# A change to a kernel

A Trainium2 kernel in Tile for eight cores. Each change is traced through the code before it is run; then its result is given, and at the end why.

## The inputs

From the reference program:

~~~python
D_MODEL = 2048
BATCH = 1
SEQ = 256
DEPTH = 1
CHUNK = 64
D_PLE = 256
FOX_HEAD_DIM = 64
FOX_WIDTH = D_MODEL // 2
FOX_HEADS = FOX_WIDTH // FOX_HEAD_DIM
Q_BLOCK = 128
SSD_HEAD_DIM = 64
SSD_WIDTH = D_MODEL // 2
SSD_HEADS = SSD_WIDTH // SSD_HEAD_DIM
SSD_GROUPS = 2
SSD_STATE = 128
SSD_CONV = 4
SSD_CONV_DIM = SSD_WIDTH + 2 * SSD_GROUPS * SSD_STATE
MIX_WIDTH = FOX_WIDTH + SSD_WIDTH
IN_SPLITS = [
    FOX_WIDTH,
    FOX_WIDTH,
    FOX_WIDTH,
    FOX_HEADS,
    SSD_WIDTH,
    SSD_GROUPS * SSD_STATE,
    SSD_GROUPS * SSD_STATE,
    SSD_WIDTH,
    SSD_HEADS,
]
IN_COLS = int(sum(IN_SPLITS))
D_FF = 5632
FFN_CONV = 3
EPS = 1e-6
kernel_name = "hybrid_fox_ssd_convffn_ple"
_drawn_inputs = setup_float32
def setup_float32(seed: int = 0) -> dict:
    key = jax.random.key(0)
    ks = jax.random.split(key, 24)
    f32 = jnp.float32
    def nrm(k, shape, scale):
        return jax.random.normal(k, shape, f32) * scale
    def gain(k, shape):
        return 1.0 + 0.05 * jax.random.normal(k, shape, f32)
    dt0 = jnp.exp(jax.random.uniform(ks[8], (DEPTH, SSD_HEADS), f32,
                                     np.log(1e-3).astype(np.float32), np.log(1e-1).astype(np.float32)))
    dt_bias = dt0 + jnp.log(-jnp.expm1(-dt0))
    return {
        "x": jax.random.normal(ks[0], (BATCH, SEQ, D_MODEL), f32),
        "p": jax.random.normal(ks[1], (DEPTH, BATCH, SEQ, D_PLE), f32),
        "mix_norm_w": gain(ks[2], (DEPTH, D_MODEL)),
        "w_in": nrm(ks[3], (DEPTH, D_MODEL, IN_COLS), D_MODEL ** -0.5),
        "fox_forget_bias": jax.random.uniform(ks[4], (DEPTH, FOX_HEADS), f32, 1.0, 4.0),
        "ssd_conv_w": nrm(ks[5], (DEPTH, SSD_CONV, SSD_CONV_DIM), SSD_CONV ** -0.5),
        "ssd_conv_b": nrm(ks[6], (DEPTH, SSD_CONV_DIM), 0.02),
        "ssd_dt_bias": dt_bias,
        "ssd_A_log": jnp.log(jax.random.uniform(ks[7], (DEPTH, SSD_HEADS), f32, 1.0, 16.0)),
        "ssd_D": gain(ks[9], (DEPTH, SSD_HEADS)),
        "ssd_norm_w": gain(ks[10], (DEPTH, SSD_WIDTH)),
        "w_out": nrm(ks[11], (DEPTH, MIX_WIDTH, D_MODEL), MIX_WIDTH ** -0.5),
        "ffn_norm_w": gain(ks[12], (DEPTH, D_MODEL)),
        "w_gate_up": nrm(ks[13], (DEPTH, D_MODEL, 2 * D_FF), D_MODEL ** -0.5),
        "ffn_conv_w": nrm(ks[14], (DEPTH, FFN_CONV, D_FF), FFN_CONV ** -0.5),
        "ffn_conv_b": nrm(ks[15], (DEPTH, D_FF), 0.02),
        "w_down": nrm(ks[16], (DEPTH, D_FF, D_MODEL), D_FF ** -0.5),
        "ple_norm_w": gain(ks[17], (DEPTH, D_MODEL)),
        "w_ple_gate": nrm(ks[18], (DEPTH, D_MODEL, D_MODEL), D_MODEL ** -0.5),
        "w_ple_proj": nrm(ks[19], (DEPTH, D_PLE, D_MODEL), D_PLE ** -0.5),
        "final_norm_w": gain(ks[20], (D_MODEL,)),
    }
def setup_float32(seed=0):
    import zlib
    import numpy as np
    out = dict(_drawn_inputs(seed))
    spreads = {}
    factors = {'ssd_conv_b': 3.428, 'ffn_conv_b': 6.964, 'ple_norm_w': 8.0}
    for name, (base, spread) in spreads.items():
        noise = np.random.default_rng([zlib.crc32(name.encode()), seed]).standard_normal(out[name].shape)
        drawn = base * np.exp(spread * noise) if base else spread * noise
        out[name] = __import__('jax').numpy.asarray(drawn.astype(out[name].dtype))
    for name, factor in factors.items():
        out[name] = (out[name] * factor).astype(out[name].dtype)
    return out
def setup_inputs():
    return {k: jnp.asarray(v).astype(jnp.bfloat16) for k, v in setup_float32(0).items()}
~~~

## The kernel

This version passes the check below.

~~~python
from contextlib import ExitStack
from concourse import mybir
import concourse.bass as bass
ALU = mybir.AluOpType
AF = mybir.ActivationFunctionType
AX = mybir.AxisListType
AXES = ("core_a", "core_b", "hbm")
EPS = 1e-6
NEG = -1e30
DEPTH = 5
CS = (0, 128, 384)
def input_shard_spec():
    return {
        "fox_forget_bias": (None, AXES),
        "ssd_dt_bias": (None, AXES),
        "ssd_A_log": (None, AXES),
        "ssd_D": (None, AXES),
        "ssd_norm_w": (None, AXES),
        "w_out": (None, None, AXES),
        "ffn_norm_w": (None, AXES),
        "ffn_conv_w": (None, None, AXES),
        "ffn_conv_b": (None, AXES),
        "w_down": (None, None, AXES),
        "ple_norm_w": (None, AXES),
        "w_ple_gate": (None, None, AXES),
        "w_ple_proj": (None, None, AXES),
        "final_norm_w": (AXES,),
    }
class VF:
    def __init__(self, f):
        self.f = f
        self.b = f[:].bitcast(mybir.dt.bfloat16)
    def __getitem__(self, i):
        return self.b[i]
def kernel(tc, ins, outs):
    nc = tc.nc
    bf = mybir.dt.bfloat16
    f32 = mybir.dt.float32
    out = outs[0]
    V, S, G, T = nc.vector, nc.scalar, nc.gpsimd, nc.tensor
    pid = nc.partition_id()
    grp = pid // 4
    groups = [list(range(8))]
    with tc.sbuf_pool(name="w", bufs=1) as W, tc.sbuf_pool(name="wk", bufs=2) as K2, \
            tc.sbuf_pool(name="wk1", bufs=1) as K1, \
            tc.psum_pool(name="mm", bufs=5) as PM, tc.psum_pool(name="mx", bufs=3) as PX, ExitStack() as es:
        E = es.enter_context(tc.sbuf_pool(name="early", bufs=1))
        win = ins["w_in"][0].rearrange("(k p) c -> p k c", p=128)
        xv = ins["x"][0].rearrange("(t p) d -> p t d", p=128)
        xt = E.tile([128, 2, 2048], bf, name="xt")
        nc.sync.dma_start(out=xt[:, 0, :], in_=xv[:, 0, :])
        pr = W.tile([16, 128], bf, name="pr")
        S.dma_start(out=pr[:], in_=ins["mix_norm_w"][0].rearrange("(a b) -> a b", b=128))
        wfd = E.tile([128, 16, 4], bf, name="wfd")
        def const(name, dt, base, fill, pattern, cm, op):
            c = W.tile([128, 128], dt, name=name)
            G.memset(c[:], base)
            G.affine_select(out=c[:], in_=c[:], pattern=pattern, compare_op=op, fill=fill, base=0,
                            channel_multiplier=cm)
            return c
        idb = const("idb", bf, 0.0, 1.0, [[-1, 128]], 1, ALU.not_equal)
        mhalf = W.tile([128, 1], f32, name="mhalf")
        G.memset(mhalf[:], -0.5)
        idf = const("idf", f32, 0.0, 1.0, [[-1, 128]], 1, ALU.not_equal)
        cbz = W.tile([128, 512], bf, name="cbz")
        V.memset(cbz[:], 0.0)
        on_h = W.tile([128, 128], bf, name="on_h")
        V.memset(on_h[:], 0.5)
        hp = W.tile([128, 4, 2], bf, name="hp")
        cvr = E.tile([4, 512], bf, name="cvr")
        pr2 = W.tile([5, 128], bf, name="pr2")
        fcr = E.tile([4, 768], bf, name="fcr")
        cw = ins["ssd_conv_w"][0]
        cb = ins["ssd_conv_b"]
        offs = {
            "xs": pid * 128 + 3088, "B": grp * 128 + 4112, "C": grp * 128 + 4368,
            "z": pid * 128 + 4624, "k": pid * 128 + 1024, "q": pid * 128, "v": pid * 128 + 2048,
        }
        wi = {}
        for n in ("xs", "B", "C", "z", "k", "q", "v"):
            wi[n] = E.tile([128, 16, 128], bf, name="wi_" + n)
            nc.sync.dma_start(out=wi[n][:], in_=win[:, :, bass.ds(offs[n], 128)])
            if n == "xs":
                nc.sync.dma_start(out=wfd[:, :, 0:2], in_=win[:, :, bass.ds(pid * 2 + 3072, 2)])
                nc.sync.dma_start(out=wfd[:, :, 2:4], in_=win[:, :, bass.ds(pid * 2 + 5648, 2)])
                for i, p in enumerate(("fox_forget_bias", "ssd_dt_bias")):
                    nc.sync.dma_start(out=hp[:, i, :], in_=ins[p][0].partition_broadcast(128))
            elif n == "B":
                for i, p in enumerate(("ssd_A_log", "ssd_D")):
                    nc.sync.dma_start(out=hp[:, 2 + i, :], in_=ins[p][0].partition_broadcast(128))
                for a, m, o in ((0, 128, pid * 128), (128, 384, grp * 128 + 1024)):
                    nc.sync.dma_start(out=cvr[:, a:a + m], in_=cw[:, bass.ds(o, m)])
            elif n == "C":
                for a, m, o in ((0, 128, pid * 128), (128, 384, grp * 128 + 1024)):
                    nc.sync.dma_start(out=cbz[0:1, a:a + m], in_=cb[:, bass.ds(o, m)])
                nc.sync.dma_start(out=pr2[4:5, :], in_=ins["ssd_norm_w"][0:1, :])
            elif n == "z":
                nc.sync.dma_start(out=pr2[0:2, :], in_=ins["ffn_norm_w"][0].rearrange("(a b) -> a b", b=128))
                nc.sync.dma_start(out=pr2[2:4, :], in_=ins["ple_norm_w"][0].rearrange("(a b) -> a b", b=128))
            elif n == "k":
                nc.sync.dma_start(out=fcr[0:3, 0:704], in_=ins["ffn_conv_w"][0])
                nc.sync.dma_start(out=fcr[3:4, 0:704], in_=ins["ffn_conv_b"][0:1, :])
        nc.sync.dma_start(out=xt[:, 1, :], in_=xv[:, 1, :])
        xo = W.tile([128, 2, 256], bf, name="xo")
        nc.sync.dma_start(out=xo[:], in_=xv[:, :, bass.ds(pid * 256, 256)])
        chain = []
        def wload(out, in_):
            d = nc.sync.dma_start(out=out, in_=in_)
            if len(chain) >= DEPTH:
                tc.add_manual_dep(d.ins, chain[-DEPTH].ins.name,
                                  mybir.DependencyInfo(mybir.DependencyClass.Sync, mybir.DependencyReason.DATA), reason="prefetch depth")
            chain.append(d)
        wo = W.tile([128, 16, 256], bf, name="wo")
        wov = ins["w_out"][0].rearrange("(k p) c -> p k c", p=128)
        for h in range(8):
            wload(wo[:, 2 * h:2 * h + 2, :], wov[:, 2 * h:2 * h + 2, :])
        wgu = W.tile([128, 16, 2, 704], bf, name="wgu")
        wguv = ins["w_gate_up"][0].rearrange("(k p) c -> p k c", p=128)
        for g in range(2):
            for c in range(16):
                wload(wgu[:, c, g, :], wguv[:, c, bass.ds(pid * 704 + g * 5632, 704)])
        wd = W.tile([128, 8, 6, 256], bf, name="wd")
        V.memset(wd[64:128, :, 5, :], 0.0)
        wdv = ins["w_down"][0].rearrange("(r q) c -> r q c", q=704)
        for r in range(8):
            for a, b in ((0, 3), (3, 5)):
                wload(wd[:, r, a:b, :], wdv[r, a * 128:b * 128, :].rearrange("(k p) c -> p k c", p=128))
        wload(wd[0:64, :, 5, :], wdv[:, 640:704, :].rearrange("r p c -> p r c"))
        pt = W.tile([128, 2, 256], bf, name="pt")
        wload(pt[:], ins["p"][0, 0].rearrange("(t p) d -> p t d", p=128))
        wpp = W.tile([128, 2, 256], bf, name="wpp")
        wload(wpp[:], ins["w_ple_proj"][0].rearrange("(k p) c -> p k c", p=128))
        fnb = W.tile([128, 256], bf, name="fnb")
        wload(fnb[:], ins["final_norm_w"][:].partition_broadcast(128))
        tri = const("tri", f32, 1.0, 0.0, [[1, 128]], -1, ALU.is_ge)
        mkl = const("mkl", bf, 0.0, NEG, [[1, 128]], -1, ALU.is_ge)
        mkq = const("mkq", bf, 0.0, NEG, [[-1, 128]], 1, ALU.is_ge)
        sgt = const("sgt", f32, 1.0, 0.0, [[-1, 128]], 1, ALU.is_gt)
        onf = W.tile([128, 128], f32, name="onf")
        V.memset(onf[:], 1.0)
        oc2 = W.tile([128, 1], bf, name="oc2")
        V.memset(oc2[:], 1.0 / 2048)
        oc1 = W.tile([128, 1], bf, name="oc1")
        V.memset(oc1[:], 1.0 / 1024)
        uc = W.tile([128, 3, 259], bf, name="uc")
        V.memset(uc[:, :, 0:3], 0.0)
        gs = W.tile([128, 6, 258], bf, name="gs")
        V.memset(gs[:], 0.0)
        prT = W.tile([128, 32], f32, name="prT")
        ps = PX.tile([128, 32], bf, name="px")
        T.transpose(ps[:, 0:16], pr[:], idb[0:16, 0:16])
        V.tensor_copy(prT[:, 0:16], ps[:, 0:16])
        mixw, ffw, plw, sdw = prT[:, 0:16], prT[:, 16:18], prT[:, 18:20], prT[:, 20:21]
        ssq = W.tile([128, 2], f32, name="ssq")
        rsc = W.tile([128, 2], f32, name="rsc")
        hT = E.tile([128, 16, 256], bf, name="hT")
        rsb = W.tile([128, 2, 128], f32, name="rsb")
        junk = E.tile([128, 2048], bf, name="junk")
        def xprep(t):
            tsl = slice(t * 128, t * 128 + 128)
            for g in range(4):
                ps = PM.tile([128, 4, 128], bf, name="pm")
                for k in range(4):
                    kk = 4 * g + k
                    T.transpose(ps[:, k, :], xt[:, t, kk * 128:(kk + 1) * 128], idb[:])
                V.tensor_tensor(out=hT[:, 4 * g:4 * g + 4, tsl], in0=ps[:],
                                in1=mixw[:, 4 * g:4 * g + 4].unsqueeze(2).to_broadcast([128, 4, 128]), op=ALU.mult)
            S.activation(junk[:], xt[:, t, :], AF.Square, accum_out=ssq[:, t:t + 1])
            V.tensor_scalar(ssq[:, t:t + 1], ssq[:, t:t + 1], 1.0 / 2048, EPS, ALU.mult, ALU.add)
            G.tensor_tensor(out=rsc[:, t:t + 1], in0=ssq[:, t:t + 1], in1=mhalf[:], op=ALU.pow)
            ps = PX.tile([128, 128], f32, name="px")
            T.matmul(ps[:], rsc[:, t:t + 1].to_broadcast([128, 128]), idf[:], start=True, stop=True)
            S.copy(rsb[:, t, :], ps[:])
        def rs(t, n):
            return rsb[:, t, :].unsqueeze(1).to_broadcast([128, n, 128])
        z4 = W.tile([128, 2, 4], f32, name="z4")
        sp = W.tile([128, 2, 4], f32, name="sp")
        e4 = W.tile([128, 2, 4], f32, name="e4")
        dA = W.tile([128, 2, 2], f32, name="dA")
        Ah = W.tile([128, 2], f32, name="Ah")
        hb = hp[:, 0:2, :].rearrange("p a b -> p (a b)")
        def gates(t):
            ps = PX.tile([128, 4], f32, name="px")
            for k in range(16):
                T.matmul(ps[:], hT[:, k, t * 128:t * 128 + 128], wfd[:, k, :], start=(k == 0), stop=(k == 15))
            V.scalar_tensor_tensor(z4[:, t, :], ps[:], rsc[:, t:t + 1], hb, ALU.mult, ALU.add)
            V.tensor_scalar(z4[:, t, 0:2], z4[:, t, 0:2], -1.0, None, ALU.mult)
            V.scalar_tensor_tensor(e4[:, t, :], z4[:, t, :], -1.0, z4[:, t, :], ALU.mult, ALU.max)
            S.activation(e4[:, t, :], e4[:, t, :], AF.Exp, scale=-1.0)
            if t == 0:
                S.activation(Ah[:], hp[:, 2, :], AF.Exp)
            S.activation(e4[:, t, :], e4[:, t, :], AF.Ln, bias=1.0)
            V.scalar_tensor_tensor(sp[:, t, :], z4[:, t, :], 0.0, e4[:, t, :], ALU.max, ALU.add)
            V.scalar_tensor_tensor(dA[:, t, :], sp[:, t, 2:4], -1.0, Ah[:], ALU.mult, ALU.mult)
        xprep(0)
        gates(0)
        ps = PX.tile([128, 32], bf, name="px")
        T.transpose(ps[:, 0:5], pr2[:], idb[0:5, 0:5])
        V.tensor_copy(prT[:, 16:21], ps[:, 0:5])
        cvc = W.tile([128, 3, 4], f32, name="cvc")
        ps = PX.tile([128, 3, 4], bf, name="px")
        for i in range(3):
            T.transpose(ps[:, i, :], cvr[:, CS[i]:CS[i] + 128], idb[0:4, 0:4])
        V.tensor_copy(cvc[:], ps[:])
        cdg = W.tile([128, 3, 4, 128], bf, name="cdg")
        for i in range(3):
            for k in range(4):
                V.tensor_scalar(cdg[:, i, k, :], idb[:], cvc[:, i, k:k + 1], 0.5, ALU.mult, ALU.mult)
        dcl = W.tile([128, 1], f32, name="dcl")
        V.tensor_copy(dcl[0:64, :], hp[0:64, 3, 0:1])
        V.tensor_copy(dcl[64:128, :], hp[64:128, 3, 1:2])
        ddg = W.tile([128, 128], bf, name="ddg")
        V.tensor_scalar(ddg[:], idb[:], dcl[:], None, ALU.mult)
        qT = W.tile([128, 2, 256], bf, name="qT")
        V.memset(qT[:], 0.0)
        kT = W.tile([128, 256], bf, name="kT")
        vn = W.tile([128, 2, 192], bf, name="vn")
        V.memset(vn[:, :, 64:128], 0.0)
        zh = W.tile([128, 256], f32, name="zh")
        def ends(ap):
            return ap.rearrange("p (a b) -> p a b", a=3)[:, 0:3:2, :]
        def in_proj(t):
            tsl = slice(t * 128, t * 128 + 128)
            ps = PM.tile([128, 4, 128], f32, name="pm")
            for i, n in enumerate(("xs", "B", "C")):
                for k in range(16):
                    T.matmul(ps[:, i, :], wi[n][:, k, :], hT[:, k, tsl], start=(k == 0), stop=(k == 15))
            V.tensor_tensor(out=uc[:, :, 3 + t * 128:131 + t * 128], in0=ps[:, 0:3, :], in1=rs(t, 3), op=ALU.mult)
            pz = {}
            for n in ("z", "k", "q", "v"):
                ps = pz[n] = PM.tile([128, 128], f32, name="pm")
                for k in range(16):
                    a, b = wi[n][:, k, :], hT[:, k, tsl]
                    if n == "v":
                        a, b = b, a
                    T.matmul(ps[:], a, b, start=(k == 0), stop=(k == 15))
                if n == "z":
                    V.scalar_tensor_tensor(zh[:, tsl], ps[:], 0.5, rsb[:, t, :], ALU.mult, ALU.mult)
                elif n == "k":
                    V.tensor_tensor(out=kT[:, tsl], in0=ps[:], in1=rsb[:, t, :], op=ALU.mult)
                elif n == "q":
                    for h in range(2):
                        hs = slice(64 * h, 64 * h + 64)
                        V.scalar_tensor_tensor(qT[hs, h, tsl], ps[hs, :], 0.125, rsb[hs, t, :], ALU.mult, ALU.mult)
                else:
                    V.tensor_scalar(ends(vn[:, t, :]), ps[:].rearrange("p (a b) -> p a b", a=2), rsc[:, t:t + 1], None,
                                    ALU.mult)
        xbc = W.tile([128, 3, 256], bf, name="xbc")
        xn = W.tile([128, 2, 192], bf, name="xn")
        V.memset(xn[:, :, 64:128], 0.0)
        pay = [VF(W.tile([128, 129], f32, name="pay%d" % t)) for t in range(2)]
        yev = [VF(W.tile([128, 8, 129], f32, name="yev%d" % t)) for t in range(2)]
        def bcol(ap):
            return ap.to_broadcast([128, 128])
        def fox(t):
            nk = t + 1
            sc = PX.tile([128, 2, 256], f32, name="px")
            for h in range(2):
                hs = slice(64 * h, 64 * h + 64)
                T.matmul(sc[:, h, 0:128 * nk], qT[:, h, t * 128:t * 128 + 128], kT[:, 0:128 * nk], start=True, stop=False)
                T.matmul(sc[:, h, 0:128], bcol(sp[:, 0, h:h + 1]), tri[:], start=False, stop=False)
                if t == 1:
                    T.matmul(sc[:, h, 128:256], bcol(sp[:, 0, h:h + 1]), onf[:], start=False, stop=False)
                    T.matmul(sc[:, h, 128:256], bcol(sp[:, 1, h:h + 1]), tri[:], start=False, stop=False)
                T.matmul(sc[:, h, t * 128:t * 128 + 128], idb[:], mkq[:], start=False, stop=True)
            nm = K2.tile([128, 2], f32, name="nm")
            V.tensor_reduce(nm[:], sc[:, :, 0:128 * nk], AX.X, ALU.max, negate=True)
            pe = K2.tile([128, 2, 256], bf, name="pe")
            sm = K2.tile([128, 2], f32, name="sm")
            for h in range(2):
                S.activation(pe[:, h, 0:128 * nk], sc[:, h, 0:128 * nk], AF.Exp, bias=nm[:, h:h + 1],
                             accum_out=sm[:, h:h + 1])
            V.reciprocal(sm[:], sm[:])
            for h in range(2):
                V.tensor_scalar(pe[:, h, 0:128 * nk], pe[:, h, 0:128 * nk], sm[:, h:h + 1], None, ALU.mult)
            pT = PX.tile([128, 2, 2, 128], bf, name="px")
            for h in range(2):
                for b in range(nk):
                    T.transpose(pT[:, h, b, :], pe[:, h, b * 128:(b + 1) * 128], idb[:])
            pTs = K1.tile([128, 2, 2, 128], bf, name="pTs")
            V.tensor_copy(pTs[:, :, 0:nk, :], pT[:, :, 0:nk, :])
            yp = PX.tile([128, 128], f32, name="px")
            for h in range(2):
                for b in range(nk):
                    T.matmul(yp[:], vn[:, b, 64 * h:64 * h + 128], pTs[:, h, b, :], start=(h == 0 and b == 0),
                             stop=(h == 1 and b == nk - 1))
            S.copy(pay[t][:, 0:128], yp[:])
        def ssd(t):
            tsl = slice(t * 128, t * 128 + 128)
            cv = PX.tile([128, 3, 128], f32, name="px")
            for i in range(3):
                for k in range(4):
                    T.matmul(cv[:, i, :], cdg[:, i, k, :], uc[:, i, t * 128 + k:t * 128 + k + 128], start=(k == 0), stop=False)
                T.matmul(cv[:, i, :], cbz[:, CS[i]:CS[i] + 128], on_h[:], start=False, stop=True)
            th = K2.tile([128, 3, 128], f32, name="th")
            S.activation(th[:], cv[:], AF.Tanh)
            V.scalar_tensor_tensor(xbc[:, :, tsl], th[:], 1.0, cv[:], ALU.add, ALU.mult)
            xp = PX.tile([128, 128], bf, name="px")
            T.transpose(xp[:], xbc[:, 0, tsl], idb[:])
            V.tensor_copy(ends(xn[:, t, :]), xp[:].rearrange("p (a b) -> p a b", a=2))
            ab = PX.tile([128, 4, 128], f32, name="px")
            for h in range(2):
                T.matmul(ab[:, h, :], bcol(dA[:, t, h:h + 1]), tri[:], start=True, stop=False)
                T.matmul(ab[:, h, :], idb[:], mkl[:], start=False, stop=True)
                if t == 1:
                    T.matmul(ab[:, 2 + h, :], bcol(dA[:, t, h:h + 1]), tri[:], start=True, stop=True)
            cl = PX.tile([128, 2, 2], f32, name="px")
            T.matmul(cl[:, 0, :], tri[:], dA[:, t, :], start=True, stop=True)
            if t == 1:
                T.matmul(cl[:, 1, :], sgt[:], dA[:, 0, :], start=True, stop=True)
            na = K2.tile([128, 2, 2], f32, name="na")
            V.tensor_scalar(na[:, 0, :], cl[:, 0, :], -1.0, None, ALU.mult)
            if t == 1:
                V.tensor_copy(na[:, 1, :], cl[:, 1, :])
            de = K1.tile([128, 4, 128], f32, name="de")
            for h in range(2):
                S.activation(de[:, h, :], ab[:, h, :], AF.Exp, bias=na[:, 0, h:h + 1])
                if t == 1:
                    S.activation(de[:, 2 + h, :], ab[:, 2 + h, :], AF.Exp, bias=na[:, 1, h:h + 1])
            gp = PX.tile([128, 2, 128], f32, name="px")
            T.matmul(gp[:, 0, :], xbc[:, 1, tsl], xbc[:, 2, tsl], start=True, stop=True)
            if t == 1:
                T.matmul(gp[:, 1, :], xbc[:, 1, 0:128], xbc[:, 2, tsl], start=True, stop=True)
            wm = K1.tile([128, 4, 128], bf, name="wm")
            for h in range(2):
                V.scalar_tensor_tensor(wm[:, h, :], de[:, h, :], sp[:, t, 2 + h:3 + h], gp[:, 0, :], ALU.mult, ALU.mult)
                if t == 1:
                    V.scalar_tensor_tensor(wm[:, 2 + h, :], de[:, 2 + h, :], sp[:, 0, 2 + h:3 + h], gp[:, 1, :],
                                           ALU.mult, ALU.mult)
            yp = PX.tile([128, 128], f32, name="px")
            T.matmul(yp[:], ddg[:], xbc[:, 0, tsl], start=True, stop=False)
            for h in range(2):
                hs = slice(64 * h, 64 * h + 128)
                if t == 1:
                    T.matmul(yp[:], xn[:, 0, hs], wm[:, 2 + h, :], start=False, stop=False)
                T.matmul(yp[:], xn[:, t, hs], wm[:, h, :], start=False, stop=(h == 1))
            tz = K2.tile([128, 128], f32, name="tz")
            S.activation(tz[:], zh[:, tsl], AF.Tanh)
            V.scalar_tensor_tensor(tz[:], tz[:], 1.0, zh[:, tsl], ALU.add, ALU.mult)
            yg = K2.tile([128, 128], f32, name="yg")
            V.tensor_tensor(out=yg[:], in0=yp[:], in1=tz[:], op=ALU.mult)
            V.tensor_scalar(pay[t][:, 128:256], yg[:], sdw, None, ALU.mult)
            sq = K2.tile([128, 128], bf, name="sqy")
            S.activation(sq[:], yg[:], AF.Square)
            ss = PX.tile([128, 1], f32, name="px")
            T.matmul(ss[:], sq[:], oc1[:], start=True, stop=True)
            V.tensor_scalar(pay[t].f[:, 128:129], ss[:], EPS / 8, None, ALU.add)
        def gather(dst, src, t):
            with tc.collective(replica_groups=groups, shared_outs=[dst.f[:]], sems=1, stream="s%d" % t) as cc:
                (recv,) = cc.sems
                inc = cc.remote_dma_broadcast_einops(dst.f[:], src.f[:], remote_sem=recv, repeat="R p f -> S p R f")
                cc.wait_inc(recv, inc, acquire=[dst.f[:]])
        def rstd_col(ev):
            st = K2.tile([128, 1], f32, name="st")
            V.tensor_reduce(st[:], ev.f[:, :, 128:129].rearrange("p r o -> p (r o)"), AX.X, ALU.add)
            G.tensor_tensor(out=st[:], in0=st[:], in1=mhalf[:], op=ALU.pow)
            return st
        def rstd_bc(st, name):
            ps = PX.tile([128, 128], f32, name="px")
            T.matmul(ps[:], bcol(st[:]), idf[:], start=True, stop=True)
            r = K2.tile([128, 128], f32, name=name)
            S.copy(r[:], ps[:])
            return r
        xoT = W.tile([128, 2, 256], bf, name="xoT")
        x1 = W.tile([128, 2, 256], f32, name="x1")
        hp1 = [VF(W.tile([128, 129], f32, name="hp1%d" % t)) for t in range(2)]
        def xres():
            ps = PX.tile([128, 2, 256], bf, name="px")
            for j in range(2):
                for t in range(2):
                    T.transpose(ps[:, j, t * 128:t * 128 + 128], xo[:, t, j * 128:j * 128 + 128], idb[:])
            V.tensor_copy(xoT[:], ps[:])
        def payload(dst, x, w):
            V.tensor_tensor(out=dst[:, 0:256].rearrange("p (j f) -> p j f", j=2), in0=x,
                            in1=w.unsqueeze(2).to_broadcast([128, 2, 128]), op=ALU.mult)
            sq = K2.tile([128, 2, 128], bf, name="sqx")
            S.activation(sq[:], x, AF.Square)
            ss = PX.tile([128, 1], f32, name="px")
            for j in range(2):
                T.matmul(ss[:], sq[:, j, :], oc2[:], start=(j == 0), stop=(j == 1))
            V.tensor_scalar(dst.f[:, 128:129], ss[:], EPS / 8, None, ALU.add)
        def out_proj(t):
            tsl = slice(t * 128, t * 128 + 128)
            st = rstd_col(yev[t])
            ps = PM.tile([128, 4, 128], f32, name="pm")
            for j in range(2):
                js = slice(128 * j, 128 * j + 128)
                for k in range(8):
                    T.matmul(ps[:, j, :], wo[:, k, js], yev[t][:, k, 0:128], start=(k == 0), stop=False)
                T.matmul(ps[:, j, :], idb[:], xoT[:, j, tsl], start=False, stop=True)
                for k in range(8):
                    T.matmul(ps[:, 2 + j, :], wo[:, 8 + k, js], yev[t][:, k, 128:256], start=(k == 0), stop=(k == 7))
            r = rstd_bc(st, "rs1")
            tm = K1.tile([128, 2, 128], f32, name="tm")
            V.tensor_tensor(out=tm[:], in0=ps[:, 2:4, :], in1=r[:].unsqueeze(1).to_broadcast([128, 2, 128]), op=ALU.mult)
            V.tensor_tensor(out=x1[:, :, tsl], in0=ps[:, 0:2, :], in1=tm[:], op=ALU.add)
            payload(hp1[t], x1[:, :, tsl], ffw)
        fcc = W.tile([128, 6, 4], f32, name="fcc")
        wtl = W.tile([128, 16, 128], bf, name="wtl")
        def ffn_params():
            ps = PX.tile([128, 6, 4], bf, name="px")
            for i in range(6):
                n = 128 if i < 5 else 64
                T.transpose(ps[0:n, i, :], fcr[:, i * 128:i * 128 + n], idb[0:4, 0:4])
            V.tensor_scalar(fcc[:, 0:5, :], ps[:, 0:5, :], 0.5, None, ALU.mult)
            V.tensor_scalar(fcc[0:64, 5, :], ps[0:64, 5, :], 0.5, None, ALU.mult)
        def tail_weights():
            for g in range(2):
                V.tensor_copy(wtl[:, :, 64 * g:64 * g + 64], wgu[:, :, g, 640:704])
        def gate_up(t, g):
            if g == 0:
                st = rstd_col(hev[t])
                self_r[t] = st
            def h(k):
                return hev[t][:, k // 2, (k % 2) * 128:(k % 2) * 128 + 128]
            gsl = slice(2 + t * 128, 130 + t * 128)
            tl = (3 * g, 3 * g + 1, 3 * g + 2)
            nu = 3 - g
            ps = PM.tile([128, 4, 128], f32, name="pm")
            for i, m in enumerate(tl):
                for k in range(16):
                    w = wgu[:, k, 0, m * 128:m * 128 + 128] if m < 5 else wtl[:, k, :]
                    T.matmul(ps[:, i, :], w, h(k), start=(k == 0), stop=(k == 15))
            if g == 0:
                self_r[t] = rstd_bc(self_r[t], "rs2")
            r = self_r[t]
            def rb(n):
                return r[:].unsqueeze(1).to_broadcast([128, n, 128])
            up = K2.tile([128, 3, 128], bf, name="up")
            V.tensor_tensor(out=gs[:, tl[0]:tl[0] + nu, gsl], in0=ps[:, 0:nu, :], in1=rb(nu), op=ALU.mult)
            if g == 1:
                V.tensor_tensor(out=gs[0:64, 5, gsl], in0=ps[0:64, 2, :], in1=r[0:64, :], op=ALU.mult)
                V.tensor_tensor(out=up[0:64, 2, :], in0=ps[64:128, 2, :], in1=r[64:128, :], op=ALU.mult)
            pu = PM.tile([128, 4, 128], f32, name="pm")
            for i in range(nu):
                m = tl[i]
                for k in range(16):
                    T.matmul(pu[:, i, :], wgu[:, k, 1, m * 128:m * 128 + 128], h(k), start=(k == 0), stop=(k == 15))
            cv = K2.tile([128, 3, 128], f32, name="cvf")
            for i, m in enumerate(tl):
                n = 128 if m < 5 else 64
                o = t * 128
                S.activation(cv[0:n, i, :], gs[0:n, m, o + 2:o + 130], AF.Identity, bias=fcc[0:n, m, 3:4],
                             scale=fcc[0:n, m, 2:3])
                for k in (1, 0):
                    V.scalar_tensor_tensor(cv[0:n, i, :], gs[0:n, m, o + k:o + k + 128], fcc[0:n, m, k:k + 1],
                                           cv[0:n, i, :], ALU.mult, ALU.add)
            th = K2.tile([128, 3, 128], f32, name="thf")
            sl = K2.tile([128, 3, 128], bf, name="s1")
            for p, a, b in ([(128, 0, 3)] if g == 0 else [(128, 0, 2), (64, 2, 3)]):
                S.activation(th[0:p, a:b, :], cv[0:p, a:b, :], AF.Tanh)
                V.scalar_tensor_tensor(sl[0:p, a:b, :], th[0:p, a:b, :], 1.0, cv[0:p, a:b, :], ALU.add, ALU.mult)
            V.tensor_tensor(out=up[:, 0:nu, :], in0=pu[:, 0:nu, :], in1=rb(nu), op=ALU.mult)
            for p, a, b in ([(128, 0, 3)] if g == 0 else [(128, 0, 2), (64, 2, 3)]):
                V.tensor_tensor(out=act[t][0:p, g, a:b, :], in0=up[0:p, a:b, :], in1=sl[0:p, a:b, :], op=ALU.mult)
        self_r = {}
        def gather_act(t, g):
            with tc.collective(replica_groups=groups, shared_outs=[aev[t][g][:]], sems=1, stream="a%d" % g) as cc:
                (recv,) = cc.sems
                inc = cc.remote_dma_broadcast_einops(aev[t][g][:], act[t][:, g, :, :].rearrange("p i f -> p (i f)"),
                                                     remote_sem=recv, repeat="R p f -> S p R f")
                cc.wait_inc(recv, inc, acquire=[aev[t][g][:]])
        hp2 = [VF(W.tile([128, 129], f32, name="hp2%d" % t)) for t in range(2)]
        x2n = [W.tile([128, 256], f32, name="x2n%d" % t) for t in range(2)]
        def down(t):
            tsl = slice(t * 128, t * 128 + 128)
            ps = PM.tile([128, 2, 128], f32, name="pm")
            for j in range(2):
                for g in range(2):
                    for r in range(8):
                        for i in range(3):
                            T.matmul(ps[:, j, :], wd[:, r, 3 * g + i, 128 * j:128 * j + 128],
                                     aev[t][g][:, r, i * 128:i * 128 + 128],
                                     start=(g == 0 and r == 0 and i == 0), stop=(g == 1 and r == 7 and i == 2))
            x2 = K1.tile([128, 2, 128], f32, name="x2")
            V.tensor_tensor(out=x2[:], in0=ps[:], in1=x1[:, :, tsl], op=ALU.add)
            payload(hp2[t], x2[:], plw)
            ps = PX.tile([128, 256], f32, name="px")
            for j in range(2):
                T.transpose(ps[:, j * 128:j * 128 + 128], x2[:, j, :], idf[:])
            S.copy(x2n[t][:], ps[:])
        pjh = W.tile([128, 2, 256], f32, name="pjh")
        def ple_proj():
            pT = W.tile([128, 2, 256], bf, name="pT2")
            ps = PX.tile([128, 2, 256], bf, name="px")
            for j in range(2):
                for t in range(2):
                    T.transpose(ps[:, j, t * 128:t * 128 + 128], pt[:, t, j * 128:j * 128 + 128], idb[:])
            V.tensor_copy(pT[:], ps[:])
            for t in range(2):
                ps = PX.tile([128, 256], f32, name="px")
                for j in range(2):
                    T.matmul(ps[:], pT[:, j, t * 128:t * 128 + 128], wpp[:, j, :], start=(j == 0), stop=(j == 1))
                V.tensor_scalar(pjh[:, t, :], ps[:], 0.5, None, ALU.mult)
        pay4 = [VF(W.tile([128, 129], f32, name="pay4%d" % t)) for t in range(2)]
        def ple(t):
            st = rstd_col(pev[t])
            V.tensor_scalar(st[:], st[:], 0.5, None, ALU.mult)
            ps = PM.tile([128, 256], f32, name="pm")
            for k in range(16):
                T.matmul(ps[:], pev[t][:, k // 2, (k % 2) * 128:(k % 2) * 128 + 128], wpg[:, k, :],
                         start=(k == 0), stop=(k == 15))
            th = K1.tile([128, 256], f32, name="thp")
            S.activation(th[:], ps[:], AF.Tanh, scale=st[:])
            V.scalar_tensor_tensor(th[:], th[:], 1.0, pjh[:, t, :], ALU.add, ALU.mult)
            x3 = K1.tile([128, 256], f32, name="x3")
            V.tensor_tensor(out=x3[:], in0=th[:], in1=x2n[t][:], op=ALU.add)
            V.tensor_tensor(out=pay4[t][:, 0:256], in0=x3[:], in1=fnb[:], op=ALU.mult)
            ss = K2.tile([128, 1], f32, name="ss4")
            sq = K2.tile([128, 256], bf, name="sq4")
            S.activation(sq[:], x3[:], AF.Square, accum_out=ss[:])
            V.tensor_scalar(pay4[t].f[:, 128:129], ss[:], 1.0 / 2048, EPS / 8, ALU.mult, ALU.add)
        def final(t):
            st = rstd_col(oev[t])
            V.tensor_scalar(oev[t][:, 0:4, 0:256], oev[t][:, 0:4, 0:256], st[:], None, ALU.mult)
            V.tensor_scalar(oev[t][:, 4:8, 0:256], oev[t][:, 4:8, 0:256], st[:], None, ALU.mult)
            ov = out[0].rearrange("(t p) (r d) -> p t r d", p=128, r=8)
            nc.sync.dma_start(out=ov[:, t, :, :], in_=oev[t][:, :, 0:256])
        in_proj(0)
        ffn_params()
        ssd(0)
        fox(0)
        xres()
        gather(yev[0], pay[0], 0)
        out_proj(0)
        hev = [VF(W.tile([128, 8, 129], f32, name="hev0"))]
        gather(hev[0], hp1[0], 0)
        xprep(1)
        gates(1)
        in_proj(1)
        ssd(1)
        fox(1)
        gather(yev[1], pay[1], 1)
        es.close()
        L = es.enter_context(tc.sbuf_pool(name="late", bufs=1, reuse_waits="tile"))
        hev.append(VF(L.tile([128, 8, 129], f32, name="hev1")))
        act = [L.tile([128, 2, 3, 128], bf, name="act%d" % t) for t in range(2)]
        for t in range(2):
            G.memset(act[t][64:128, 1, 2, :], 0.0)
        aev = [[L.tile([128, 8, 384], bf, name="aev%d%d" % (t, g)) for g in range(2)] for t in range(2)]
        pev = yev
        oev = [VF(L.tile([128, 8, 129], f32, name="oev%d" % t)) for t in range(2)]
        wpg = L.tile([128, 16, 256], bf, name="wpg")
        wpgv = ins["w_ple_gate"][0].rearrange("(k p) c -> p k c", p=128)
        for h in range(8):
            wload(wpg[:, 2 * h:2 * h + 2, :], wpgv[:, 2 * h:2 * h + 2, :])
        gate_up(0, 0)
        tail_weights()
        out_proj(1)
        gather(hev[1], hp1[1], 1)
        gather_act(0, 0)
        gate_up(0, 1)
        gather_act(0, 1)
        ple_proj()
        gate_up(1, 0)
        gather_act(1, 0)
        gate_up(1, 1)
        gather_act(1, 1)
        down(0)
        gather(pev[0], hp2[0], 0)
        down(1)
        gather(pev[1], hp2[1], 1)
        ple(0)
        gather(oev[0], pay4[0], 0)
        ple(1)
        gather(oev[1], pay4[1], 1)
        final(0)
        final(1)
~~~

## The check

Each version is built for the chip and then run in the instruction-level simulator with its race detector on. The run must end, and the outputs must be finite and agree with the reference within bounds. A version can fail by a data race, a semaphore race, a deadlock, NaN or inf, wrong values, a read of memory that it has not written, or a refusal by the build. The simulator fills memory that was never written with NaN and refuses most reads of bytes that still belong to an earlier tile. Tile gives a tile its slot at its first write; tiles of one tag take their slots in the order in which the code first writes them, while other ready work may be reordered; a deadlock over slots is found when the kernel is built. The race detector takes semaphore waits and drains, with what follows from them, as order. Queue order serves between TensorE's matmuls and transposes, except in the row-tile case below; on another engine it does not order a compute instruction's write after an earlier compute instruction's read, whatever the distance. It also counts as data races, when nothing orders them, two engines on one PSUM bank and 32-partition quadrant, reads included; two matmuls from different row tiles of one tiling mode into one bank and quadrant; and two Pool instructions in which different Q7 cores both read or both write the same 16 partitions, the cores being counted from each operand's start partition. A wait on an engine's compute instruction covers its earlier compute instructions. Most reads of SBUF or PSUM bytes last written under another tensor's name are refused, padding included.

## Change 1, to the kernel above

~~~diff
--- before.py
+++ after.py
@@ -44,7 +44,8 @@
     with tc.sbuf_pool(name="w", bufs=1) as W, tc.sbuf_pool(name="wk", bufs=2) as K2, \
             tc.sbuf_pool(name="wk1", bufs=1) as K1, \
             tc.psum_pool(name="mm", bufs=5) as PM, tc.psum_pool(name="mx", bufs=3) as PX, ExitStack() as es:
-        E = es.enter_context(tc.sbuf_pool(name="early", bufs=1))
+        ee = ExitStack()
+        E = ee.enter_context(tc.sbuf_pool(name="early", bufs=1))
         win = ins["w_in"][0].rearrange("(k p) c -> p k c", p=128)
         xv = ins["x"][0].rearrange("(t p) d -> p t d", p=128)
         xt = E.tile([128, 2, 2048], bf, name="xt")
@@ -85,6 +86,7 @@
                 nc.sync.dma_start(out=wfd[:, :, 2:4], in_=win[:, :, bass.ds(pid * 2 + 5648, 2)])
                 for i, p in enumerate(("fox_forget_bias", "ssd_dt_bias")):
                     nc.sync.dma_start(out=hp[:, i, :], in_=ins[p][0].partition_broadcast(128))
+                nc.sync.dma_start(out=xt[:, 1, :], in_=xv[:, 1, :])
             elif n == "B":
                 for i, p in enumerate(("ssd_A_log", "ssd_D")):
                     nc.sync.dma_start(out=hp[:, 2 + i, :], in_=ins[p][0].partition_broadcast(128))
@@ -100,7 +102,6 @@
             elif n == "k":
                 nc.sync.dma_start(out=fcr[0:3, 0:704], in_=ins["ffn_conv_w"][0])
                 nc.sync.dma_start(out=fcr[3:4, 0:704], in_=ins["ffn_conv_b"][0:1, :])
-        nc.sync.dma_start(out=xt[:, 1, :], in_=xv[:, 1, :])
         xo = W.tile([128, 2, 256], bf, name="xo")
         nc.sync.dma_start(out=xo[:], in_=xv[:, :, bass.ds(pid * 256, 256)])
         chain = []
@@ -146,6 +147,7 @@
         V.memset(uc[:, :, 0:3], 0.0)
         gs = W.tile([128, 6, 258], bf, name="gs")
         V.memset(gs[:], 0.0)
+        es.enter_context(tc.manual_schedule(engines={mybir.EngineType.PE, mybir.EngineType.DVE, mybir.EngineType.Activation}))
         prT = W.tile([128, 32], f32, name="prT")
         ps = PX.tile([128, 32], bf, name="px")
         T.transpose(ps[:, 0:16], pr[:], idb[0:16, 0:16])
@@ -168,6 +170,7 @@
             S.activation(junk[:], xt[:, t, :], AF.Square, accum_out=ssq[:, t:t + 1])
             V.tensor_scalar(ssq[:, t:t + 1], ssq[:, t:t + 1], 1.0 / 2048, EPS, ALU.mult, ALU.add)
             G.tensor_tensor(out=rsc[:, t:t + 1], in0=ssq[:, t:t + 1], in1=mhalf[:], op=ALU.pow)
+        def xstat(t):
             ps = PX.tile([128, 128], f32, name="px")
             T.matmul(ps[:], rsc[:, t:t + 1].to_broadcast([128, 128]), idf[:], start=True, stop=True)
             S.copy(rsb[:, t, :], ps[:])
@@ -179,38 +182,39 @@
         dA = W.tile([128, 2, 2], f32, name="dA")
         Ah = W.tile([128, 2], f32, name="Ah")
         hb = hp[:, 0:2, :].rearrange("p a b -> p (a b)")
-        def gates(t):
-            ps = PX.tile([128, 4], f32, name="px")
-            for k in range(16):
-                T.matmul(ps[:], hT[:, k, t * 128:t * 128 + 128], wfd[:, k, :], start=(k == 0), stop=(k == 15))
-            V.scalar_tensor_tensor(z4[:, t, :], ps[:], rsc[:, t:t + 1], hb, ALU.mult, ALU.add)
-            V.tensor_scalar(z4[:, t, 0:2], z4[:, t, 0:2], -1.0, None, ALU.mult)
-            V.scalar_tensor_tensor(e4[:, t, :], z4[:, t, :], -1.0, z4[:, t, :], ALU.mult, ALU.max)
-            S.activation(e4[:, t, :], e4[:, t, :], AF.Exp, scale=-1.0)
-            if t == 0:
-                S.activation(Ah[:], hp[:, 2, :], AF.Exp)
-            S.activation(e4[:, t, :], e4[:, t, :], AF.Ln, bias=1.0)
-            V.scalar_tensor_tensor(sp[:, t, :], z4[:, t, :], 0.0, e4[:, t, :], ALU.max, ALU.add)
-            V.scalar_tensor_tensor(dA[:, t, :], sp[:, t, 2:4], -1.0, Ah[:], ALU.mult, ALU.mult)
-        xprep(0)
-        gates(0)
-        ps = PX.tile([128, 32], bf, name="px")
-        T.transpose(ps[:, 0:5], pr2[:], idb[0:5, 0:5])
-        V.tensor_copy(prT[:, 16:21], ps[:, 0:5])
+        def gates():
+            ps = PX.tile([128, 2, 4], f32, name="px")
+            for t in range(2):
+                for k in range(16):
+                    T.matmul(ps[:, t, :], hT[:, k, t * 128:t * 128 + 128], wfd[:, k, :], start=(k == 0), stop=(k == 15))
+            for t in range(2):
+                V.scalar_tensor_tensor(z4[:, t, :], ps[:, t, :], rsc[:, t:t + 1], hb, ALU.mult, ALU.add)
+            V.tensor_scalar(z4[:, :, 0:2], z4[:, :, 0:2], -1.0, None, ALU.mult)
+            V.scalar_tensor_tensor(e4[:], z4[:], -1.0, z4[:], ALU.mult, ALU.max)
+            S.activation(e4[:], e4[:], AF.Exp, scale=-1.0)
+            S.activation(Ah[:], hp[:, 2, :], AF.Exp)
+            S.activation(e4[:], e4[:], AF.Ln, bias=1.0)
+            V.scalar_tensor_tensor(sp[:], z4[:], 0.0, e4[:], ALU.max, ALU.add)
+            for t in range(2):
+                V.scalar_tensor_tensor(dA[:, t, :], sp[:, t, 2:4], -1.0, Ah[:], ALU.mult, ALU.mult)
         cvc = W.tile([128, 3, 4], f32, name="cvc")
-        ps = PX.tile([128, 3, 4], bf, name="px")
-        for i in range(3):
-            T.transpose(ps[:, i, :], cvr[:, CS[i]:CS[i] + 128], idb[0:4, 0:4])
-        V.tensor_copy(cvc[:], ps[:])
         cdg = W.tile([128, 3, 4, 128], bf, name="cdg")
-        for i in range(3):
-            for k in range(4):
-                V.tensor_scalar(cdg[:, i, k, :], idb[:], cvc[:, i, k:k + 1], 0.5, ALU.mult, ALU.mult)
         dcl = W.tile([128, 1], f32, name="dcl")
-        V.tensor_copy(dcl[0:64, :], hp[0:64, 3, 0:1])
-        V.tensor_copy(dcl[64:128, :], hp[64:128, 3, 1:2])
         ddg = W.tile([128, 128], bf, name="ddg")
-        V.tensor_scalar(ddg[:], idb[:], dcl[:], None, ALU.mult)
+        def ssd_params():
+            ps = PX.tile([128, 32], bf, name="px")
+            T.transpose(ps[:, 0:5], pr2[:], idb[0:5, 0:5])
+            V.tensor_copy(prT[:, 16:21], ps[:, 0:5])
+            ps = PX.tile([128, 3, 4], bf, name="px")
+            for i in range(3):
+                T.transpose(ps[:, i, :], cvr[:, CS[i]:CS[i] + 128], idb[0:4, 0:4])
+            V.tensor_copy(cvc[:], ps[:])
+            for i in range(3):
+                for k in range(4):
+                    V.tensor_scalar(cdg[:, i, k, :], idb[:], cvc[:, i, k:k + 1], 0.5, ALU.mult, ALU.mult)
+            V.tensor_copy(dcl[0:64, :], hp[0:64, 3, 0:1])
+            V.tensor_copy(dcl[64:128, :], hp[64:128, 3, 1:2])
+            V.tensor_scalar(ddg[:], idb[:], dcl[:], None, ALU.mult)
         qT = W.tile([128, 2, 256], bf, name="qT")
         V.memset(qT[:], 0.0)
         kT = W.tile([128, 256], bf, name="kT")
@@ -219,32 +223,30 @@
         zh = W.tile([128, 256], f32, name="zh")
         def ends(ap):
             return ap.rearrange("p (a b) -> p a b", a=3)[:, 0:3:2, :]
-        def in_proj(t):
-            tsl = slice(t * 128, t * 128 + 128)
-            ps = PM.tile([128, 4, 128], f32, name="pm")
-            for i, n in enumerate(("xs", "B", "C")):
-                for k in range(16):
-                    T.matmul(ps[:, i, :], wi[n][:, k, :], hT[:, k, tsl], start=(k == 0), stop=(k == 15))
-            V.tensor_tensor(out=uc[:, :, 3 + t * 128:131 + t * 128], in0=ps[:, 0:3, :], in1=rs(t, 3), op=ALU.mult)
-            pz = {}
-            for n in ("z", "k", "q", "v"):
-                ps = pz[n] = PM.tile([128, 128], f32, name="pm")
-                for k in range(16):
-                    a, b = wi[n][:, k, :], hT[:, k, tsl]
-                    if n == "v":
-                        a, b = b, a
-                    T.matmul(ps[:], a, b, start=(k == 0), stop=(k == 15))
-                if n == "z":
-                    V.scalar_tensor_tensor(zh[:, tsl], ps[:], 0.5, rsb[:, t, :], ALU.mult, ALU.mult)
-                elif n == "k":
-                    V.tensor_tensor(out=kT[:, tsl], in0=ps[:], in1=rsb[:, t, :], op=ALU.mult)
-                elif n == "q":
-                    for h in range(2):
-                        hs = slice(64 * h, 64 * h + 64)
-                        V.scalar_tensor_tensor(qT[hs, h, tsl], ps[hs, :], 0.125, rsb[hs, t, :], ALU.mult, ALU.mult)
-                else:
-                    V.tensor_scalar(ends(vn[:, t, :]), ps[:].rearrange("p (a b) -> p a b", a=2), rsc[:, t:t + 1], None,
-                                    ALU.mult)
+        def proj(n, t, mid=None):
+            tsl = slice(t * 128, t * 128 + 128)
+            ps = PM.tile([128, 128], f32, name="pm")
+            for k in range(16):
+                a, b = wi[n][:, k, :], hT[:, k, tsl]
+                if n == "v":
+                    a, b = b, a
+                T.matmul(ps[:], a, b, start=(k == 0), stop=(k == 15))
+            if mid:
+                mid(t)
+            if n in ("xs", "B", "C"):
+                V.tensor_tensor(out=uc[:, ("xs", "B", "C").index(n), 3 + t * 128:131 + t * 128], in0=ps[:],
+                                in1=rsb[:, t, :], op=ALU.mult)
+            elif n == "z":
+                V.scalar_tensor_tensor(zh[:, tsl], ps[:], 0.5, rsb[:, t, :], ALU.mult, ALU.mult)
+            elif n == "k":
+                V.tensor_tensor(out=kT[:, tsl], in0=ps[:], in1=rsb[:, t, :], op=ALU.mult)
+            elif n == "q":
+                for h in range(2):
+                    hs = slice(64 * h, 64 * h + 64)
+                    V.scalar_tensor_tensor(qT[hs, h, tsl], ps[hs, :], 0.125, rsb[hs, t, :], ALU.mult, ALU.mult)
+            else:
+                V.tensor_scalar(ends(vn[:, t, :]), ps[:].rearrange("p (a b) -> p a b", a=2), rsc[:, t:t + 1], None,
+                                ALU.mult)
         xbc = W.tile([128, 3, 256], bf, name="xbc")
         xn = W.tile([128, 2, 192], bf, name="xn")
         V.memset(xn[:, :, 64:128], 0.0)
@@ -252,7 +254,8 @@
         yev = [VF(W.tile([128, 8, 129], f32, name="yev%d" % t)) for t in range(2)]
         def bcol(ap):
             return ap.to_broadcast([128, 128])
-        def fox(t):
+        pes = {}
+        def fox_a(t):
             nk = t + 1
             sc = PX.tile([128, 2, 256], f32, name="px")
             for h in range(2):
@@ -273,6 +276,9 @@
             V.reciprocal(sm[:], sm[:])
             for h in range(2):
                 V.tensor_scalar(pe[:, h, 0:128 * nk], pe[:, h, 0:128 * nk], sm[:, h:h + 1], None, ALU.mult)
+            pes[t] = pe
+        def fox_b(t):
+            nk, pe = t + 1, pes[t]
             pT = PX.tile([128, 2, 2, 128], bf, name="px")
             for h in range(2):
                 for b in range(nk):
@@ -285,7 +291,7 @@
                     T.matmul(yp[:], vn[:, b, 64 * h:64 * h + 128], pTs[:, h, b, :], start=(h == 0 and b == 0),
                              stop=(h == 1 and b == nk - 1))
             S.copy(pay[t][:, 0:128], yp[:])
-        def ssd(t):
+        def conv(t):
             tsl = slice(t * 128, t * 128 + 128)
             cv = PX.tile([128, 3, 128], f32, name="px")
             for i in range(3):
@@ -295,9 +301,8 @@
             th = K2.tile([128, 3, 128], f32, name="th")
             S.activation(th[:], cv[:], AF.Tanh)
             V.scalar_tensor_tensor(xbc[:, :, tsl], th[:], 1.0, cv[:], ALU.add, ALU.mult)
-            xp = PX.tile([128, 128], bf, name="px")
-            T.transpose(xp[:], xbc[:, 0, tsl], idb[:])
-            V.tensor_copy(ends(xn[:, t, :]), xp[:].rearrange("p (a b) -> p a b", a=2))
+        sst = {}
+        def decay(t):
             ab = PX.tile([128, 4, 128], f32, name="px")
             for h in range(2):
                 T.matmul(ab[:, h, :], bcol(dA[:, t, h:h + 1]), tri[:], start=True, stop=False)
@@ -317,16 +322,33 @@
                 S.activation(de[:, h, :], ab[:, h, :], AF.Exp, bias=na[:, 0, h:h + 1])
                 if t == 1:
                     S.activation(de[:, 2 + h, :], ab[:, 2 + h, :], AF.Exp, bias=na[:, 1, h:h + 1])
+            sst[t] = {'de': de}
+        def zgate(t):
+            tsl = slice(t * 128, t * 128 + 128)
+            tz = K2.tile([128, 128], f32, name="tz")
+            S.activation(tz[:], zh[:, tsl], AF.Tanh)
+            V.scalar_tensor_tensor(tz[:], tz[:], 1.0, zh[:, tsl], ALU.add, ALU.mult)
+            sst[t]['tz'] = tz
+        def ssd_a(t):
+            tsl = slice(t * 128, t * 128 + 128)
+            de = sst[t]['de']
             gp = PX.tile([128, 2, 128], f32, name="px")
             T.matmul(gp[:, 0, :], xbc[:, 1, tsl], xbc[:, 2, tsl], start=True, stop=True)
             if t == 1:
                 T.matmul(gp[:, 1, :], xbc[:, 1, 0:128], xbc[:, 2, tsl], start=True, stop=True)
+            xp = PX.tile([128, 128], bf, name="px")
+            T.transpose(xp[:], xbc[:, 0, tsl], idb[:])
+            V.tensor_copy(ends(xn[:, t, :]), xp[:].rearrange("p (a b) -> p a b", a=2))
             wm = K1.tile([128, 4, 128], bf, name="wm")
             for h in range(2):
                 V.scalar_tensor_tensor(wm[:, h, :], de[:, h, :], sp[:, t, 2 + h:3 + h], gp[:, 0, :], ALU.mult, ALU.mult)
                 if t == 1:
                     V.scalar_tensor_tensor(wm[:, 2 + h, :], de[:, 2 + h, :], sp[:, 0, 2 + h:3 + h], gp[:, 1, :],
                                            ALU.mult, ALU.mult)
+            sst[t]['wm'] = wm
+        def ssd_b(t):
+            tsl = slice(t * 128, t * 128 + 128)
+            tz, wm = sst[t]['tz'], sst[t]['wm']
             yp = PX.tile([128, 128], f32, name="px")
             T.matmul(yp[:], ddg[:], xbc[:, 0, tsl], start=True, stop=False)
             for h in range(2):
@@ -334,16 +356,15 @@
                 if t == 1:
                     T.matmul(yp[:], xn[:, 0, hs], wm[:, 2 + h, :], start=False, stop=False)
                 T.matmul(yp[:], xn[:, t, hs], wm[:, h, :], start=False, stop=(h == 1))
-            tz = K2.tile([128, 128], f32, name="tz")
-            S.activation(tz[:], zh[:, tsl], AF.Tanh)
-            V.scalar_tensor_tensor(tz[:], tz[:], 1.0, zh[:, tsl], ALU.add, ALU.mult)
             yg = K2.tile([128, 128], f32, name="yg")
             V.tensor_tensor(out=yg[:], in0=yp[:], in1=tz[:], op=ALU.mult)
-            V.tensor_scalar(pay[t][:, 128:256], yg[:], sdw, None, ALU.mult)
             sq = K2.tile([128, 128], bf, name="sqy")
             S.activation(sq[:], yg[:], AF.Square)
+            V.tensor_scalar(pay[t][:, 128:256], yg[:], sdw, None, ALU.mult)
+            sst[t]['sq'] = sq
+        def ssd_c(t):
             ss = PX.tile([128, 1], f32, name="px")
-            T.matmul(ss[:], sq[:], oc1[:], start=True, stop=True)
+            T.matmul(ss[:], sst[t]['sq'][:], oc1[:], start=True, stop=True)
             V.tensor_scalar(pay[t].f[:, 128:129], ss[:], EPS / 8, None, ALU.add)
         def gather(dst, src, t):
             with tc.collective(replica_groups=groups, shared_outs=[dst.f[:]], sems=1, stream="s%d" % t) as cc:
@@ -516,22 +537,49 @@
             V.tensor_scalar(oev[t][:, 4:8, 0:256], oev[t][:, 4:8, 0:256], st[:], None, ALU.mult)
             ov = out[0].rearrange("(t p) (r d) -> p t r d", p=128, r=8)
             nc.sync.dma_start(out=ov[:, t, :, :], in_=oev[t][:, :, 0:256])
-        in_proj(0)
+        hev = [VF(W.tile([128, 8, 129], f32, name="hev0"))]
+        xprep(0)
+        proj("xs", 0, xstat)
+        xprep(1)
+        gates()
+        proj("xs", 1, xstat)
+        ssd_params()
+        proj("B", 0)
+        decay(0)
+        proj("B", 1)
+        proj("C", 0)
+        conv(0)
+        proj("C", 1)
+        decay(1)
         ffn_params()
-        ssd(0)
-        fox(0)
+        proj("z", 0)
+        ssd_a(0)
+        zgate(0)
+        conv(1)
+        proj("z", 1)
+        ssd_b(0)
+        zgate(1)
+        proj("k", 0)
+        ssd_c(0)
+        ssd_a(1)
+        proj("k", 1)
         xres()
+        proj("q", 0)
+        ssd_b(1)
+        fox_a(0)
+        proj("q", 1)
+        ssd_c(1)
+        proj("v", 0)
+        fox_b(0)
         gather(yev[0], pay[0], 0)
+        fox_a(1)
+        proj("v", 1)
+        fox_b(1)
+        gather(yev[1], pay[1], 1)
         out_proj(0)
-        hev = [VF(W.tile([128, 8, 129], f32, name="hev0"))]
         gather(hev[0], hp1[0], 0)
-        xprep(1)
-        gates(1)
-        in_proj(1)
-        ssd(1)
-        fox(1)
-        gather(yev[1], pay[1], 1)
-        es.close()
+        out_proj(1)
+        ee.close()
         L = es.enter_context(tc.sbuf_pool(name="late", bufs=1, reuse_waits="tile"))
         hev.append(VF(L.tile([128, 8, 129], f32, name="hev1")))
         act = [L.tile([128, 2, 3, 128], bf, name="act%d" % t) for t in range(2)]
@@ -544,18 +592,17 @@
         wpgv = ins["w_ple_gate"][0].rearrange("(k p) c -> p k c", p=128)
         for h in range(8):
             wload(wpg[:, 2 * h:2 * h + 2, :], wpgv[:, 2 * h:2 * h + 2, :])
+        gather(hev[1], hp1[1], 1)
         gate_up(0, 0)
+        gather_act(0, 0)
         tail_weights()
-        out_proj(1)
-        gather(hev[1], hp1[1], 1)
-        gather_act(0, 0)
         gate_up(0, 1)
         gather_act(0, 1)
-        ple_proj()
         gate_up(1, 0)
         gather_act(1, 0)
         gate_up(1, 1)
         gather_act(1, 1)
+        ple_proj()
         down(0)
         gather(pev[0], hp2[0], 0)
         down(1)
~~~

### Trace

1. The diff in order.
 - Pool stack: `E` moves from `es` to a new `ee`. `tc.manual_schedule` for PE, DVE and Activation is entered on `es`. `ee.close()` replaces `es.close()`.
 - DMA: the load of `xt[:, 1, :]` moves up to follow `wi["xs"]`.
 - `xprep` loses its tail to `xstat` (tag `px`, `rsb`).
 - `gates()` does both halves in one `px` tile [128,2,4].
 - `ssd_params` wraps the `prT`, `cvc`, `cdg`, `dcl`, `ddg` work.
 - `in_proj` becomes `proj(n, t, mid)`, one `pm` tile per projection.
 - `fox` splits into `fox_a`/`fox_b` (`pes`). `ssd` splits into `conv`, `decay`, `zgate`, `ssd_a`, `ssd_b`, `ssd_c` (`sst`).
 - The main sequence is interleaved; `hev0` is created earlier; `out_proj(1)` goes before `ee.close()`; `ple_proj` goes later.

2. Pool stack. Is `E` still the last opened pool when it closes? `W`, `K2`, `K1`, `PM`, `PX` precede it and `L` is entered after `ee.close()`. The schedule context on `es` is not a pool and leaves after `L`. Every reader of an early tile (`wi`, `hT`, `xt`, `wfd`, `cvr`, `fcr`, `junk`) is traced before `ee.close()`: the last is `proj("v", 1)`, with `ffn_params` well before. `L` tiles take those bytes with `reuse_waits="tile"`. No read lies behind the close.

3. Moved load. `xt[:, 1, :]` is still written before `xprep(1)` reads it, under the same name. It closes.

4. `xprep`/`xstat`. `proj("xs", 0, xstat)` runs 16 matmuls, then `mid(t)` makes `rsb[:, 0, :]`, then DVE reads `rsb`. `rsc` comes from the GpSimd `pow` in `xprep(0)`. For t=1 the order is `xprep(1)`, `gates()`, `proj("xs", 1, xstat)`. Every later `proj` of either t finds `rsb[:, t, :]` written.

5. `gates`. Two accumulation groups share a bank: does the second `start` destroy the first? The t=0 group ends at k=15 before t=1 begins, and the Trainium skill's PSUM page states that the first flag clears bits, not data, so `ps[:, 0, :]` keeps its sum. DVE reads follow all 32 matmuls. `z4[:, :, 0:2]` is three-dimensional, all SBUF operands start at partition 0, and only one tensor input is in PSUM. `Ah` is made before `dA`. Both halves of `sp`, `dA` are complete before `decay(0)`.

6. Dataflow of the sequence, by hand.
 - `conv(0)` needs `uc` of xs0, B0, C0: all projected before it. At k=3 it reads columns 3 to 130; the t=1 writes begin at 131.
 - `conv(1)` needs xs1, B1, C1 as well: `proj("C", 1)` is before it.
 - `zgate(0)` adds to `sst[0]`, made by `decay(0)`; `zgate(1)` follows `decay(1)`; each follows its `proj("z", t)`.
 - `ssd_b(0)` has `tz`, `wm`, `xn[0]`; `ssd_a(1)` has `xbc` of both halves; `ssd_b(1)` reads `xn[:, 0]` from `ssd_a(0)`.
 - `fox_a(0)` follows k0, q0; `fox_a(1)` follows k1, q1; `fox_b(t)` follows its v.
 - `gather(yev[0])` comes after `ssd_c(0)`, `ssd_b(0)`, `fox_b(0)`, so all 129 words of `pay[0]` are written; `pay[1]` likewise.
 - `xres` precedes `out_proj(0)`. `sdw` and `ffw` come from `ssd_params`, which precedes both users.

7. Slots of `K2` (two each) under the new overlap. `tz`: tz0 and tz1 live together, two slots. Both `na` are used inside `decay`. `pe`: `fox_b(0)` ends the use of pe0 before `fox_a(1)`. `sqy`: sq0 is read by `ssd_c(0)` before `ssd_b(1)`. `rs2`: the second is made in `gate_up(1, 0)`, after the last use of the first. These fit.

8. Slots of `K1` (one each). `wm`: wm0 is last read in `ssd_b(0)`, before `ssd_a(1)` writes wm1. `de` is different: `de = K1.tile(...)` is written by `decay(0)`, then by `decay(1)`, while the last reader of de0 is `ssd_a(0)`, traced after `decay(1)`. With three engines held to code order, does the write of de1 wait for something behind it?
 - ACT stops at the first Exp of `decay(1)` until `wm` for t=0 has read de0 on DVE.
 - DVE before that `wm`: `na` of `decay(1)` (reads `cl`), `fcc` of `ffn_params`, `zh` of z0, the `xn` copy. None reads ACT output after the blocked Exp; `rsb[:, 0, :]` and `sp` are older.
 - PE before that `wm`: `ab`, `cl`, the six `fcr` transposes, 16 z0 matmuls, `gp`, `xp`. `gp` needs `xbc` half 0 from `conv(0)`, whose Tanh is before the blocked Exp on ACT.
 - ACT code between the blocked Exp and `ssd_a(0)`: none except the rest of `decay(1)`; `zgate(0)` is after `ssd_a(0)`.
 So the data edges have no cycle: ACT stalls, PE and DVE pass.

9. That stall must also be checked for `px` (three slots). `ab` of t=1 stays held until ACT runs. `cl` is released by DVE `na`; the `ffn_params` tile is released by `fcc`; then `gp` and `xp` are held. Peak: `ab`, `gp`, `xp` = 3. Exactly three fit, provided that a tile takes any free slot rather than a strict rotation. Tile allocates slots from the pool of free ones, so `gp` takes a slot freed by `cl` or the parameter tile and not the one under `ab`. Then `xn`, `wm` run, de0 is released, de1 is written. The next `px` tile, cv of `conv(1)`, waits for `xp`, freed by a DVE copy that precedes `wm`. No cycle.

10. `pm` (five slots): each `proj` tile is released by its own DVE instruction, and `xprep` uses four in turn; `gate_up` holds two. All other `px` tiles are finished within their function, at most two at once (`sc` alone, `pT` and `yp`, `ab` and `cl`). These waits go backward in code order.

11. PSUM banks. Every PSUM tile is at most 2 KiB, and inside one tile Tile orders same-bank accesses of two engines. `gp` now has both matmuls and then `xp` in another bank before DVE reads. Matmuls span full row tiles, or the small transposes each start at partition 0.

12. Collectives. All cores trace one order. `pev = yev` is overwritten only after `out_proj(0)` and `out_proj(1)`, both now earlier than before. `hev[1]` lies in `L`; its gather awaits the release of early tiles, whose last readers do not depend on it.

13. Tail. `tail_weights` still precedes `gate_up(0, 1)`, the first reader of `wtl`. `ple_proj` writes `pjh` before `ple(0)`. The `act` memsets stay in front of `gather_act`. Tile sizes and tags are unchanged in SBUF, so no space sum is needed.

14. Weighing. No read of unwritten data, wrong value or unordered access was found. The riskiest new access is the write of de1 into the single `de` slot ahead of `ssd_a(0)`; it closes because `V.scalar_tensor_tensor(wm[:, h, :], de[:, h, :], ...)` for t=0 depends on nothing behind that write and `px` peaks at three. The remaining doubt is a slot deadlock, if the manual order or slot choice is stricter than a free pool. The forecast is a pass.

Verdict before the run: it passes the check (chance of passing: 77 in 100).

### Result

The version passed the check.

## Why change 1 passed

A near version read memory that it had not written, or went out of bounds:

~~~text
concourse.bass_interp.WorkerFailure: Worker process crashed during simulation: 1 (exit code 1), 2 (exit code 1), 3 (exit code 1), 4 (exit code 1), 5 (exit code 1), 6 (exit code 1), 7 (exit code 1), 8 (exit code 1)
Worker 1 raised RuntimeError: Attempt to read data for sbuf tensor rsb_278 (id: 45) accessed memory that's uninitialized
(The other workers' errors are in this exception's `raised`, and on stderr.)
~~~

From that version to this one:

~~~diff
--- before.py
+++ after.py
@@ -224,5 +224,5 @@
         def ends(ap):
             return ap.rearrange("p (a b) -> p a b", a=3)[:, 0:3:2, :]
-        def proj(n, t):
+        def proj(n, t, mid=None):
             tsl = slice(t * 128, t * 128 + 128)
             ps = PM.tile([128, 128], f32, name="pm")
@@ -232,4 +232,6 @@
                     a, b = b, a
                 T.matmul(ps[:], a, b, start=(k == 0), stop=(k == 15))
+            if mid:
+                mid(t)
             if n in ("xs", "B", "C"):
                 V.tensor_tensor(out=uc[:, ("xs", "B", "C").index(n), 3 + t * 128:131 + t * 128], in0=ps[:],
@@ -538,10 +540,8 @@
         hev = [VF(W.tile([128, 8, 129], f32, name="hev0"))]
         xprep(0)
-        proj("xs", 0)
-        xstat(0)
+        proj("xs", 0, xstat)
         xprep(1)
         gates()
-        proj("xs", 1)
-        xstat(1)
+        proj("xs", 1, xstat)
         ssd_params()
         proj("B", 0)
~~~

The place most easily broken is the split of `xprep`: the row that fills `rsb[:, t, :]` moved into `xstat`, while `proj("xs", t)` multiplies by `rsb[:, t, :]`. Tile derives its dependencies from the accesses in the order in which the code makes them, so a read traced before the write of its bytes has no producer to wait for.

The line that keeps it right is `mid(t)`, placed between the sixteen matmuls and the `V.tensor_tensor(... in1=rsb[:, t, :] ...)` that writes `uc`. Through `proj("xs", 0, xstat)` the copy `S.copy(rsb[:, t, :], ps[:])` precedes that read, and the ones for z, k and q.

The near version called `proj("xs", 0)` and then `xstat(0)`. Its first reader of `rsb` came before any writer, and all eight workers crashed; worker 1's message names `rsb_278` as uninitialized. The message does not name the instruction; the `uc` multiply for t=0 is the likely reader, being the first in code order. The deciding rule is in the code and the message together.

The single `de` slot also holds: `wm` for t=0, its last reader, needs nothing that stands behind the Exp of `decay(1)`.

On a chip. No chip run of this version is shown, and a pass in the simulator leaves that open.

The trace in hindsight. The forecast was right. Step 4 decided it: it puts the write of `rsb[:, 0, :]` by `mid(t)` ahead of the DVE read, the very order the near version lacked.

Step 7 is false in "tz0 and tz1 live together": `ssd_b(0)`, the last reader of tz0, comes in code order before `zgate(1)` writes tz1. The two slots suffice all the same.

Step 12 is false in "both now earlier than before": `out_proj(1)` moved up, ahead of `gate_up(0, 0)`, but `out_proj(0)` moved down, behind `fox_b(1)` and `gather(yev[1], pay[1], 1)`. Its conclusion stands, since `gather(pev[0], hp2[0], 0)` still follows both.

Step 9 rests on free slot choice, stated by the tool's notes but not by a printed line. The pass settles the doubt over a slot deadlock for this build; the schedule's exact strictness stays unshown.

To carry over. When a helper's tail that writes a tile is split off and the calls are interleaved, check that the new call still comes, in code order, before the first read of that tile, including reads inside the function it is passed to.
